# A change to a kernel

A Trainium2 kernel in Tile for eight cores. Each change is traced through the code before it is run; then its result is given, and at the end why.

## The inputs

From the reference program:

~~~python
D_MODEL = 1024
BATCH = 1
SEQ = 512
DEPTH = 2
GRID_W = 64
Q_BLOCK = 128
ROPE_THETA = 10000.0
EPS = 1e-6
N_HEADS_A = 8
N_KV_A = 2
GROUP_A = N_HEADS_A // N_KV_A
HEAD_DIM_A = 64
WIDTH_A = N_HEADS_A * HEAD_DIM_A
N_HEADS_B = 8
Q_LORA = 384
KV_LORA = 256
QK_NOPE = 64
QK_ROPE = 32
V_DIM_B = 64
WIDTH_B = N_HEADS_B * V_DIM_B
IN_SIZES = (WIDTH_A, N_KV_A * HEAD_DIM_A, N_KV_A * HEAD_DIM_A, Q_LORA, KV_LORA, QK_ROPE, D_MODEL, D_MODEL)
IN_COLS = sum(IN_SIZES)
N_MOD = 6
N_EXPERTS = 16
N_GROUPS = 4
EXPERTS_PER_GROUP = N_EXPERTS // N_GROUPS
TOP_K = 2
D_EXPERT = 512
MOE_BLOCK = 128
kernel_name = "hybrid_gqa_mla_grouped_moe_encoder"
_drawn_inputs = setup_float32
def setup_float32(seed: int = 0) -> dict:
    key = jax.random.key(0)
    ks = jax.random.split(key, 22)
    f32 = jnp.float32
    nrm = lambda k, shape, s: jax.random.normal(k, shape, f32) * s
    gain = lambda k, shape: 1.0 + 0.01 * jax.random.normal(k, shape, f32)
    return {
        "x": nrm(ks[0], (BATCH, SEQ, D_MODEL), 1.0),
        "c": nrm(ks[1], (BATCH, D_MODEL), 1.0),
        "w_ada": nrm(ks[2], (DEPTH, D_MODEL, N_MOD * D_MODEL), 0.5 * D_MODEL ** -0.5),
        "b_ada": nrm(ks[3], (DEPTH, N_MOD * D_MODEL), 0.01),
        "norm1": gain(ks[4], (DEPTH, D_MODEL)),
        "w_in": nrm(ks[5], (DEPTH, D_MODEL, IN_COLS), D_MODEL ** -0.5),
        "q_norm_a": gain(ks[6], (DEPTH, HEAD_DIM_A)),
        "k_norm_a": gain(ks[7], (DEPTH, HEAD_DIM_A)),
        "q_a_norm": gain(ks[8], (DEPTH, Q_LORA)),
        "kv_norm": gain(ks[9], (DEPTH, KV_LORA)),
        "w_q_b": nrm(ks[10], (DEPTH, Q_LORA, N_HEADS_B * (QK_NOPE + QK_ROPE)), Q_LORA ** -0.5),
        "w_kv_b": nrm(ks[11], (DEPTH, KV_LORA, N_HEADS_B * (QK_NOPE + V_DIM_B)), KV_LORA ** -0.5),
        "w_proj_a": nrm(ks[12], (DEPTH, WIDTH_A, D_MODEL), WIDTH_A ** -0.5),
        "w_proj_b": nrm(ks[13], (DEPTH, WIDTH_B, D_MODEL), WIDTH_B ** -0.5),
        "w_o": nrm(ks[14], (DEPTH, D_MODEL, D_MODEL), D_MODEL ** -0.5),
        "norm2": gain(ks[15], (DEPTH, D_MODEL)),
        "w_router": nrm(ks[16], (D_MODEL, N_EXPERTS), D_MODEL ** -0.5),
        "router_bias": nrm(ks[17], (N_EXPERTS,), 0.01),
        "w1": nrm(ks[18], (DEPTH, N_EXPERTS, D_MODEL, D_EXPERT), D_MODEL ** -0.5),
        "w3": nrm(ks[19], (DEPTH, N_EXPERTS, D_MODEL, D_EXPERT), D_MODEL ** -0.5),
        "w2": nrm(ks[20], (DEPTH, N_EXPERTS, D_EXPERT, D_MODEL), D_EXPERT ** -0.5),
        "norm_f": gain(ks[21], (D_MODEL,)),
    }
def setup_float32(seed=0):
    import zlib
    import numpy as np
    out = dict(_drawn_inputs(seed))
    spreads = {}
    factors = {'norm1': 5.885,
     'q_norm_a': 8.0,
     'k_norm_a': 8.0,
     'q_a_norm': 8.0,
     'kv_norm': 8.0,
     'norm_f': 5.486}
    for name, (base, spread) in spreads.items():
        noise = np.random.default_rng([zlib.crc32(name.encode()), seed]).standard_normal(out[name].shape)
        drawn = base * np.exp(spread * noise) if base else spread * noise
        out[name] = __import__('jax').numpy.asarray(drawn.astype(out[name].dtype))
    for name, factor in factors.items():
        out[name] = (out[name] * factor).astype(out[name].dtype)
    return out
def setup_inputs():
    return {k: jnp.asarray(v).astype(jnp.bfloat16) for k, v in setup_float32(0).items()}
~~~

## The kernel

This version passes the check below. Parts that the changes do not touch are left out, as marked.

~~~python
import numpy as np
import concourse.bass as bass
from concourse import mybir
BF, F16, F32, F32R = mybir.dt.bfloat16, mybir.dt.float16, mybir.dt.float32, mybir.dt.float32r
ALU, ACT, AX = mybir.AluOpType, mybir.ActivationFunctionType, mybir.AxisListType
G8 = [list(range(8))]
C8 = ("core_a", "core_b", "hbm")
EPS = 1e-6
def input_shard_spec():
    return {
        "x": (None, C8, None), "c": (None, C8), "w_ada": (None, C8, None),
        "w1": (None, C8, None, None), "w3": (None, C8, None, None), "w2": (None, C8, None, None),
    }
def rope_tables():
    row = np.repeat(np.arange(8, dtype=np.float32), 64)
    col = np.tile(np.arange(64, dtype=np.float32), 8)
    def cs(rot):
# ... lines 18 to 20 left out
        return np.cos(ang).T.astype(np.float32), np.sin(ang).T.astype(np.float32)
    ca, sa = cs(64)
    cb, sb = cs(32)
    ta = np.concatenate([ca, ca, -sa, sa], 0)
    tbr = np.concatenate([cb, cb, -sb, sb], 0)
    tb = np.concatenate([np.ones((64, 512), np.float32), tbr], 0) * np.float32(96.0 ** -0.5)
    tk = np.ascontiguousarray(tbr.reshape(64, 8, 64).transpose(1, 0, 2))
    return ta, tb.astype(np.float32), tk
def kernel(tc, ins, outs):
    nc = tc.nc
    out = outs[0]
    V, S, P, T, Y = nc.vector, nc.scalar, nc.gpsimd, nc.tensor, nc.sync
# ... lines 33 to 35 left out
        for j in range(2):
            sel_np[r, 2 * r + j, j, :] = 1.0
    d_ta = nc.inline_tensor(ta_np, name="ropea")
    d_tb = nc.inline_tensor(tb_np, name="ropeb")
    d_tk = nc.inline_tensor(tk_np, name="ropek")
    d_sel = nc.inline_tensor(sel_np, name="expsel")
    d_id = nc.inline_tensor(np.eye(128, dtype=np.float32), name="ident")
    pid = Y.partition_id()
    with tc.sbuf_pool(name="const", bufs=1) as cst, tc.sbuf_pool(name="wt", bufs=1) as wt, \
            tc.sbuf_pool(name="act", bufs=1) as act, tc.sbuf_pool(name="tmp", bufs=2) as tmp, \
# ... lines 46 to 132 stand in the diff
        V.tensor_copy(idh[:], id32[:])
        ones32 = cst.tile([128, 128], F32, name="ones32")
        V.memset(ones32[:], 1.0)
        ones = cst.tile([128, 128], F32R, name="ones")
        V.tensor_copy(ones[:], ones32[:])
        epsc = cst.tile([128, 1], F32, name="epsc")
# ... lines 139 to 147 stand in the diff
        rb32 = cst.tile([64, 16], F32, name="rb32")
        P.tensor_copy(rb32[:], rb[:])
        xT = act.tile([128, 8, 64], F32, name="xT")
        pt = bank((128, 8, 64), BF)
        for k in range(8):
            T.transpose(pt[:, k, :], xr[:, k * 128:(k + 1) * 128], idb[0:64, 0:64])
        V.tensor_copy(xT[:], pt[:])
        vec1 = cst.tile([128, 96], F32, name="vec1")
        pt = bank((128, 96), BF)
        T.transpose(pt[:], vr1[:], idb[0:96, 0:96])
        V.tensor_copy(vec1[:], pt[:])
        vec2 = cst.tile([128, 54], F32, name="vec2")
        pt = bank((128, 54), BF)
        T.transpose(pt[:], vr2[:], idb[0:54, 0:54])
        V.tensor_copy(vec2[:], pt[:])
        c32 = cst.tile([128, 1], F32, name="c32")
        V.tensor_copy(c32[:], crow[:])
        cth = cst.tile([128, 1], F32, name="cth")
        S.activation(cth[:], c32[:], ACT.Tanh, scale=0.5)
        cs = cst.tile([128, 1], F32, name="cs")
        V.scalar_tensor_tensor(cs[:], cth[:], 1.0, c32[:], ALU.add, ALU.mult)
        V.tensor_scalar(cs[:], cs[:], 0.5, None, ALU.mult)
        c2 = cst.tile([128, 2], F16, name="c2")
# ... lines 171 to 177 stand in the diff
                T.matmul(pm[:, j, :], wada[:, g // 48, (g % 48) * 128:(g % 48 + 1) * 128], c2[:], start=True, stop=True)
# ... lines 179 to 185 stand in the diff
        def mv(l, m):
            return mod[:, l * 48 + m * 8:l * 48 + m * 8 + 8]
        def norm_scale(nvec, sc, name):
            a = cst.tile([128, 8], F32, name=name)
            V.scalar_tensor_tensor(a[:], sc, 1.0, nvec, ALU.add, ALU.mult)
            return a
        def rstd_of(dst, src, inv_n):
            S.activation(dst, src, ACT.Ln, scale=inv_n, bias=epsc[:][0:dst.shape[0]])
            S.activation(dst, dst, ACT.Exp, scale=-0.5)
        def newton(r, v, inv_n, tag):
            t = tmp.tile([128, r.free_size()], F32, name="nw" + tag, tag=tag, bufs=5 if tag == "f2k" else 1)[0:r.shape[0]]
            if len(r.shape) == 3:
                t = t.rearrange("p (a b) -> p a b", a=r.shape[1])
            V.tensor_tensor(t, r, r, ALU.mult)
            V.tensor_tensor(t, t, v, ALU.mult)
# ... lines 201 to 206 stand in the diff
            for k in range(8):
# ... lines 208 to 214 stand in the diff
                    V.tensor_scalar(h[:, k, :], h[:, k, :], A[:, k:k + 1], None, ALU.mult)
# ... lines 216 to 223 stand in the diff
            h = layer_norm(A1, mv(l, 0))
            hl = act.tile([128, 2, 8, 64], F16, name="hl")
            V.tensor_copy(hl[:, 0], h[:])
# ... lines 227 to 233 stand in the diff
                for k in range(8):
                    for i in range(nt):
                        T.matmul(pl[0:m, s, :], w["lat"][:, k, s * 128:s * 128 + m], hl[:, i, k, :],
                                 start=(k == 0 and i == 0), stop=(k == 7 and i == nt - 1))
            FS, on = (F32, ones32) if two else (F32R, ones)
            sql = tmp.tile([128, 5, 64], F32, name="sql", bufs=1)[:].bitcast(FS)
            S.activation(sql, pl[:, 0:5, :], ACT.Square)
            latg = tmp.tile([128, 5, 64], F32, name="latg", bufs=1)
            for s in range(5):
                col = 44 + l * 3 + s if s < 3 else 50 + l * 2 + s - 3
                V.tensor_scalar(latg[:, s, :], pl[:, s, :], vec2[:, col:col + 1], None, ALU.mult)
            krp = tmp.tile([64, 64], F32, name="krp")
            V.tensor_tensor(krp[:], pl[0:64, 5, :], tkb[:], ALU.mult)
            pst = bank((128, 2, 64))
            for s in range(3):
                T.matmul(pst[:, 0, :], on[:], sql[:, s, :], start=(s == 0), stop=(s == 2))
            for s in range(2):
                T.matmul(pst[:, 1, :], on[:], sql[:, 3 + s, :], start=(s == 0), stop=(s == 1))
            rl = tmp.tile([128, 2, 64], F32, name="rl")
            S.activation(rl[:, 0, :], pst[:, 0, :], ACT.Ln, scale=1.0 / 384, bias=epsc[:])
            S.activation(rl[:, 1, :], pst[:, 1, :], ACT.Ln, scale=1.0 / 256, bias=epsc[:])
            S.activation(rl[:], rl[:], ACT.Exp, scale=-0.5)
            if two:
                newton(rl[:, 0], pst[:, 0], 1.0 / 384, "nwl")
                newton(rl[:, 1], pst[:, 1], 1.0 / 256, "nwl")
            V.tensor_tensor(latg[:, 0:3], latg[:, 0:3], rl[:, 0:1, :].to_broadcast([128, 3, 64]), ALU.mult)
            V.tensor_tensor(latg[:, 3:5], latg[:, 3:5], rl[:, 1:2, :].to_broadcast([128, 2, 64]), ALU.mult)
            ls = act.tile([128, 2, 6, 64], F16, name="ls")[:, 0:nt]
            P.memset(ls[0:64, :, 5, :], 0.0)
            kr = tmp.tile([32, 64], F32, name="kr")
            V.tensor_tensor(kr[:], krp[0:32], krp[32:64], ALU.add)
            V.tensor_copy(ls[:, 0, 0:5], latg[:])
            for q in (64, 96):
                V.tensor_copy(ls[q:q + 32, 0, 5, :], kr[:])
            if two:
                V.tensor_tensor(ls[:, 1, 0:5], latg[:], ls[:, 0, 0:5], ALU.subtract)
                krh = tmp.tile([32, 64], F16, name="krh")
                V.tensor_copy(krh[:], kr[:])
# ... lines 272 to 278 stand in the diff
                    for k in range(8):
                        T.matmul(b[:], wt_[:, k, :] if cols is None else wt_[:, k, cols, :], hT[i][:, k, :],
                                 start=(i == 0 and k == 0), stop=(i == nt - 1 and k == 7))
                return b
            def split(dst_hi, dst_lo, src):
# ... lines 284 to 326 stand in the diff
                for j in range(nt):
# ... lines 328 to 372 stand in the diff
                for k in range(3):
                    T.matmul(pqb[:], w["qb"][:, k, :], latT[:, i, k, :], start=(n == 0), stop=(n == 3 * nt - 1))
                    n += 1
            qb32 = tmp.tile([128, 512], F32, name="prk", tag="f2k", bufs=5)
            V.tensor_tensor(qb32[:], pqb[:], tb[:], ALU.mult)
            qb = [act.tile([128, 512], F16, name=f"qb{i}") for i in range(nt)]
            split(qb[0][:], qb[1][:] if two else None, qb32[:])
            pkb = bank((64, 512))
            n = 0
            for i in range(nt):
                for k in range(2):
                    T.matmul(pkb[:], w["kvb"][:, k, 0:64], latT[:, i, 3 + k, :], start=(n == 0), stop=(n == 2 * nt - 1))
                    n += 1
            kb = [act.tile([128, 512], F16, name=f"kb{i}") for i in range(nt)]
            split(kb[0][0:64], kb[1][0:64] if two else None, pkb[:])
            for i in range(nt):
                P.tensor_copy(kb[i][64:128], latT[64:128, i, 5, :])
            pvb = bank((128, 4, 64))
            for i in range(4):
                n = 0
                for j in range(nt):
                    for k in range(2):
# ... lines 395 to 419 stand in the diff
                for r in range(8):
                    for i in range(nt):
                        st = dict(start=(n == 0), stop=(n == 8 * nt - 1))
                        T.matmul(ya[:, m, :], w["p"][0:64, r, m * 128:(m + 1) * 128], orc[0:64, r, i, :], **st)
                        T.matmul(yb[:, m, :], w["p"][64:128, r, m * 128:(m + 1) * 128], orc[64:128, r, i, :], **st)
                        n += 1
            u = tmp.tile([128, 8, 64], F32, name="mu", tag="f2k", bufs=5)
            v = tmp.tile([128, 8, 64], F32, name="mvv", tag="f2k", bufs=5)
            V.scalar_tensor_tensor(u[:], gr[:, :, 0, :], 1.0, ya[:], ALU.add, ALU.mult)
            V.scalar_tensor_tensor(v[:], gr[:, :, 1, :], 1.0, yb[:], ALU.add, ALU.mult)
            V.tensor_tensor(u[:], u[:], v[:], ALU.add)
            mh = [act.tile([128, 8, 64], F16, name=f"mh{i}") for i in range(nt)]
            split(mh[0][:], mh[1][:] if two else None, u[:])
            g1 = cst.tile([128, 8], F32, name=f"g1_{l}")
            V.tensor_scalar(g1[:], mv(l, 2), 0.5, None, ALU.mult)
            po = bank((128, 8, 64))
            for m in range(8):
                n = 0
                for k in range(8):
                    for i in range(nt):
                        T.matmul(po[:, m, :], w["o"][:, k, m * 128:(m + 1) * 128], mh[i][:, k, :], start=(n == 0), stop=(n == 8 * nt - 1))
# ... lines 441 to 453 stand in the diff
            sm = lambda shape, nm: tmp.tile([64] + list(shape), F32, name="r_" + nm)
            sc = sm([16], "sc")
            S.activation(sc[:], pr[:], ACT.Tanh, scale=0.5)
            V.tensor_scalar(sc[:], sc[:], 0.5, 0.5, ALU.mult, ALU.add)
            bi = sm([4, 4], "bi")
            V.tensor_tensor(bi[:].rearrange("p g e -> p (g e)"), sc[:], rb32[:], ALU.add)
            hi, lo = sm([4, 2], "hi"), sm([4, 2], "lo")
            V.tensor_tensor(hi[:], bi[:, :, 0:2], bi[:, :, 2:4], ALU.max)
            V.tensor_tensor(lo[:], bi[:, :, 0:2], bi[:, :, 2:4], ALU.min)
            t1, s2, l2 = sm([4], "t1"), sm([4], "s2"), sm([4], "l2")
# ... lines 464 to 467 left out
            V.tensor_tensor(t1[:], t1[:], s2[:], ALU.add)
            gm = sm([1], "gm")
            V.tensor_reduce(gm[:], t1[:], AX.X, ALU.max)
            pen = sm([4], "pen")
            V.tensor_scalar(pen[:], t1[:], gm[:], 1.0, ALU.is_ge, ALU.subtract)
            V.tensor_scalar(pen[:], pen[:], 1e9, None, ALU.mult)
            mk = sm([4, 4], "mk")
            V.tensor_tensor(mk[:], bi[:], pen[:][:, :, None].to_broadcast([64, 4, 4]), ALU.add)
# ... lines 476 to 479 left out
            V.scalar_tensor_tensor(gt[:], mk2, t8[:, 1:2], sc[:], ALU.is_ge, ALU.mult)
            gsum = sm([1], "gsum")
            V.tensor_reduce(gsum[:], gt[:], AX.X, ALU.add)
            V.reciprocal(gsum[:], gsum[:])
            V.tensor_scalar(gt[:], gt[:], gsum[:], 0.5, ALU.mult, ALU.mult)
            pg = bank((16, 64))
            T.transpose(pg[:], gt[:], id32[0:64, 0:64])
# ... lines 487 to 489 left out
            exch([(gT[:].rearrange("e (r t) -> e r t", t=64), gl[:], dict(repeat="R e t -> S e R t"))])
            ac = act.tile([128, 8, 512], F16, name="hT1")
            for e in range(2):
                w1, w3, _ = ew[e]
                pge = bank()
                T.matmul(pge[:], sel[:, e, :], gT[:], start=True, stop=True)
                gb = tmp.tile([128, 512], F32, name="gb", tag="f2k", bufs=5)
                S.activation(gb[:], pge[:], ACT.Copy)
                for m in range(4):
                    h1, h3 = bank(), bank()
                    for ww, hh in ((w1, h1), (w3, h3)):
                        for k in range(8):
                            T.matmul(hh[:], ww[:, k, m * 128:(m + 1) * 128], hT[:, k, :], start=(k == 0), stop=(k == 7))
                    th = tmp.tile([128, 512], F32, name="th", tag="f2k", bufs=5)
                    S.activation(th[:], h1[:], ACT.Tanh, scale=0.5)
                    V.scalar_tensor_tensor(th[:], th[:], 1.0, h1[:], ALU.add, ALU.mult)
                    V.tensor_tensor(th[:], th[:], gb[:], ALU.mult)
                    V.tensor_tensor(ac[:, e * 4 + m, :], th[:], h3[:], ALU.mult)
            ys = act.tile([128, 2, 6, 512], F16, name="latT")[:].rearrange("p i s t -> p (i s) t")[:, 0:8]
            for m in range(8):
                py = bank()
                for e in range(2):
                    for k in range(4):
                        T.matmul(py[:], ew[e][2][:, k, m * 128:(m + 1) * 128], ac[:, e * 4 + k, :], start=(e == 0 and k == 0), stop=(e == 1 and k == 3))
                if m % 2:
                    S.activation(ys[:, m, :], py[:], ACT.Copy)
# ... lines 516 to 536 stand in the diff
        tm = act.tile([64, 8, 128], BF, name="tm")
        pt = bank((64, 8, 128), BF)
        for k in range(8):
            T.transpose(pt[:, k, :], hb[:, k, :], idb[:])
        V.tensor_copy(tm[:], pt[:])
        og = wt.tile([128, 8, 1024], BF, name="wp")[0:64]
        exch([(og[:], tm[:].rearrange("p a b -> p (a b)"), dict(repeat="R p c -> S p R c"))])
        Y.dma_start(out=out[0].rearrange("(r t) d -> t r d", t=64), in_=og[:])
~~~

## The check

Each version is built for the chip and then run in the instruction-level simulator with its race detector on. The run must end, and the outputs must be finite and agree with the reference within bounds. A version can fail by a data race, a semaphore race, a deadlock, NaN or inf, wrong values, a read of memory that it has not written, or a refusal by the build. The simulator fills memory that was never written with NaN and refuses most reads of bytes that still belong to an earlier tile. Tile gives a tile its slot at its first write; tiles of one tag take their slots in the order in which the code first writes them, while other ready work may be reordered; a deadlock over slots is found when the kernel is built. The race detector takes semaphore waits and drains, with what follows from them, as order. Queue order serves between TensorE's matmuls and transposes, except in the row-tile case below; on another engine it does not order a compute instruction's write after an earlier compute instruction's read, whatever the distance. It also counts as data races, when nothing orders them, two engines on one PSUM bank and 32-partition quadrant, reads included; two matmuls from different row tiles of one tiling mode into one bank and quadrant; and two Pool instructions in which different Q7 cores both read or both write the same 16 partitions, the cores being counted from each operand's start partition. A wait on an engine's compute instruction covers its earlier compute instructions. Most reads of SBUF or PSUM bytes last written under another tensor's name are refused, padding included.

## Change 1, to the kernel above

~~~diff
--- before.py
+++ after.py
@@ -46,87 +46,97 @@
             tc.psum_pool(name="ps", bufs=8) as ps:
         def bank(shape=(128, 512), dt=F32):
             return ps.tile(list(shape), dt, name="bank", tag="bank")
-        def exch(pairs):
+        marks = {}
+        def exch(pairs, mark=None):
             with tc.collective(replica_groups=G8, shared_outs=[o for o, _, _ in pairs], sems=len(pairs)) as cc:
+                waits = []
                 for (o, i, kw), sem in zip(pairs, cc.sems):
-                    inc = cc.remote_dma_broadcast_einops(o, i, remote_sem=sem, **kw)
+                    waits.append((sem, cc.remote_dma_broadcast_einops(o, i, remote_sem=sem, **kw), o))
+                if mark:
+                    marks[mark] = cc.last_trigger
+                for sem, inc, o in waits:
                     cc.wait_inc(sem, inc, acquire=[o])
-        S.preload_act_table_set("natural_log_exp_and_others")
+        def load(dst, src, after=None, eng=None):
+            i = (eng or Y).dma_start(out=dst, in_=src)
+            if after:
+                tc.add_manual_dep(i.ins, marks[after].ins.name,
+                                  mybir.DependencyInfo(mybir.DependencyClass.Sync, mybir.DependencyReason.DATA))
+        LNEXP, EXPTANH = "natural_log_exp_and_others", "exp_and_others"
+        S.preload_act_table_set(EXPTANH)
         xr = cst.tile([64, 1024], BF, name="xr")
         Y.dma_start(out=xr[:], in_=ins["x"][0])
         crow = cst.tile([128, 1], BF, name="crow")
-        Y.dma_start(out=crow[:], in_=ins["c"].rearrange("o p -> p o"))
+        S.dma_start(out=crow[:], in_=ins["c"].rearrange("o p -> p o"))
         wada = wt.tile([128, 12288], BF, name="ex", bufs=2)[:].rearrange("p (l c) -> p l c", l=2)
         Y.dma_start(out=wada[:, 0, 0:2048], in_=ins["w_ada"][0, :, 0:2048])
         id32 = cst.tile([128, 128], F32, name="id32")
-        Y.dma_start(out=id32[:], in_=d_id[:, :])
+        S.dma_start(out=id32[:], in_=d_id[:, :])
         vr1 = cst.tile([96, 128], BF, name="vr1")
-        Y.dma_start(out=vr1[:], in_=ins["b_ada"].rearrange("l (m p) -> (l m) p", p=128))
+        S.dma_start(out=vr1[:], in_=ins["b_ada"].rearrange("l (m p) -> (l m) p", p=128))
         vr2 = cst.tile([54, 128], BF, name="vr2")
-        Y.dma_start(out=vr2[0:16], in_=ins["norm1"].rearrange("l (m p) -> (l m) p", p=128))
-        Y.dma_start(out=vr2[16:32], in_=ins["norm2"].rearrange("l (m p) -> (l m) p", p=128))
-        Y.dma_start(out=vr2[32:40], in_=ins["norm_f"].rearrange("(m p) -> m p", p=128))
+        S.dma_start(out=vr2[0:16], in_=ins["norm1"].rearrange("l (m p) -> (l m) p", p=128))
+        S.dma_start(out=vr2[16:32], in_=ins["norm2"].rearrange("l (m p) -> (l m) p", p=128))
+        S.dma_start(out=vr2[32:40], in_=ins["norm_f"].rearrange("(m p) -> m p", p=128))
         for j, nm in ((40, "q_norm_a"), (42, "k_norm_a")):
-            Y.dma_start(out=vr2[j:j + 2, 0:64], in_=ins[nm][:, :])
-            Y.dma_start(out=vr2[j:j + 2, 64:96], in_=ins[nm][:, 32:64])
-            Y.dma_start(out=vr2[j:j + 2, 96:128], in_=ins[nm][:, 0:32])
-        Y.dma_start(out=vr2[44:50], in_=ins["q_a_norm"].rearrange("l (m p) -> (l m) p", p=128))
-        Y.dma_start(out=vr2[50:54], in_=ins["kv_norm"].rearrange("l (m p) -> (l m) p", p=128))
+            S.dma_start(out=vr2[j:j + 2, 0:64], in_=ins[nm][:, :])
+            S.dma_start(out=vr2[j:j + 2, 64:96], in_=ins[nm][:, 32:64])
+            S.dma_start(out=vr2[j:j + 2, 96:128], in_=ins[nm][:, 0:32])
+        S.dma_start(out=vr2[44:50], in_=ins["q_a_norm"].rearrange("l (m p) -> (l m) p", p=128))
+        S.dma_start(out=vr2[50:54], in_=ins["kv_norm"].rearrange("l (m p) -> (l m) p", p=128))
         tkb = cst.tile([64, 64], F32, name="tkb")
         Y.dma_start(out=tkb[:], in_=d_tk[bass.ds(pid, 1)].rearrange("o p t -> p (o t)"))
         ta = cst.tile([128, 512], F32, name="ta")
-        Y.dma_start(out=ta[:], in_=d_ta[:, :])
         tb = cst.tile([128, 512], F32, name="tb")
-        Y.dma_start(out=tb[:], in_=d_tb[:, :])
         sel = cst.tile([16, 2, 128], F32, name="sel")
-        Y.dma_start(out=sel[:], in_=d_sel[bass.ds(pid, 1)].rearrange("o e j m -> e (o j) m"))
         wr = cst.tile([128, 8, 16], BF, name="wr")
-        Y.dma_start(out=wr[:], in_=ins["w_router"].rearrange("(k p) e -> p k e", p=128))
+        S.dma_start(out=wr[:], in_=ins["w_router"].rearrange("(k p) e -> p k e", p=128))
         rb = cst.tile([64, 16], BF, name="rb")
-        Y.dma_start(out=rb[:], in_=ins["router_bias"][None, :].to_broadcast([64, 16]))
-        def mixer_weights(l):
-            w = {}
+        S.dma_start(out=rb[:], in_=ins["router_bias"][None, :].to_broadcast([64, 16]))
+        def mixer_weights(l, part, after=None):
+            w = W[l]
             wi = ins["w_in"][l].rearrange("(k p) c -> p k c", p=128)
-            wl = w["lat"] = wt.tile([128, 8, 704], BF, name="wlat")
-            Y.dma_start(out=wl[:, :, 0:672], in_=wi[:, :, 768:1440])
-            P.tensor_copy(wl[:, :, 672:688], wl[:, :, 656:672])
-            P.tensor_copy(wl[:, :, 688:704], wl[:, :, 640:656])
-            wq = w["q"] = wt.tile([128, 8, 128], BF, name="wq")
-            Y.dma_start(out=wq[:, :, 0:64], in_=wi[:, :, bass.ds(pid * 64, 64)])
-            wk = w["k"] = wt.tile([128, 8, 128], BF, name="wk")
-            Y.dma_start(out=wk[:, :, 0:64], in_=wi[:, :, bass.ds((pid // 4) * 64 + 512, 64)])
-            for a in (wq, wk):
-                P.tensor_copy(a[:, :, 64:96], a[:, :, 32:64])
-                P.tensor_copy(a[:, :, 96:128], a[:, :, 0:32])
-            wv = w["v"] = wt.tile([128, 8, 64], BF, name="wv")
-            Y.dma_start(out=wv[:], in_=wi[:, :, bass.ds((pid // 4) * 64 + 640, 64)])
-            wg = w["g"] = wt.tile([128, 8, 2, 128], BF, name="wg")
-            Y.dma_start(out=wg[:, :, 0, :], in_=wi[:, :, bass.ds(pid * 128 + 1440, 128)])
-            Y.dma_start(out=wg[:, :, 1, :], in_=wi[:, :, bass.ds(pid * 128 + 2464, 128)])
-            wqb = w["qb"] = wt.tile([128, 3, 128], BF, name="wqb")
-            Y.dma_start(out=wqb[:, :, 0:96], in_=ins["w_q_b"][l].rearrange("(k p) c -> p k c", p=128)[:, :, bass.ds(pid * 96, 96)])
-            P.tensor_copy(wqb[:, :, 96:112], wqb[:, :, 80:96])
-            P.tensor_copy(wqb[:, :, 112:128], wqb[:, :, 64:80])
-            wkv = w["kvb"] = wt.tile([128, 2, 128], BF, name="wkv")
-            Y.dma_start(out=wkv[:], in_=ins["w_kv_b"][l].rearrange("(k p) c -> p k c", p=128)[:, :, bass.ds(pid * 128, 128)])
-            wp = w["p"] = wt.tile([128, 8, 1024], BF, name="wp")
-            Y.dma_start(out=wp[0:64], in_=ins["w_proj_a"][l].rearrange("(r p) c -> p r c", p=64))
-            Y.dma_start(out=wp[64:128], in_=ins["w_proj_b"][l].rearrange("(r p) c -> p r c", p=64))
-            wo = w["o"] = wt.tile([128, 8, 1024], BF, name="wo")
-            Y.dma_start(out=wo[:], in_=ins["w_o"][l].rearrange("(k p) c -> p k c", p=128))
-            return w
-        def expert_weights(l, e):
-            t = wt.tile([128, 12288], BF, name="ex", bufs=2)
-            a = t[:, 0:4096].rearrange("p (k c) -> p k c", k=8)
-            b = t[:, 4096:8192].rearrange("p (k c) -> p k c", k=8)
-            c = t[:, 8192:12288].rearrange("p (k c) -> p k c", k=4)
-            Y.dma_start(out=a, in_=ins["w1"][l, e].rearrange("(k p) c -> p k c", p=128))
-            Y.dma_start(out=b, in_=ins["w3"][l, e].rearrange("(k p) c -> p k c", p=128))
-            Y.dma_start(out=c, in_=ins["w2"][l, e].rearrange("(k p) c -> p k c", p=128))
-            return a, b, c
-        W0 = mixer_weights(0)
-        Y.dma_start(out=wada[:, 0, 2048:6144], in_=ins["w_ada"][0, :, 2048:6144])
-        Y.dma_start(out=wada[:, 1, :], in_=ins["w_ada"][1])
+            if part == 0:
+                wk = w["k"] = wt.tile([128, 8, 128], BF, name="wk")
+                load(wk[:, :, 0:64], wi[:, :, bass.ds((pid // 4) * 64 + 512, 64)], after)
+                wq = w["q"] = wt.tile([128, 8, 128], BF, name="wq")
+                load(wq[:, :, 0:64], wi[:, :, bass.ds(pid * 64, 64)], after)
+                wv = w["v"] = wt.tile([128, 8, 64], BF, name="wv")
+                load(wv[:], wi[:, :, bass.ds((pid // 4) * 64 + 640, 64)], after)
+                for a in (wk, wq):
+                    P.tensor_copy(a[:, :, 64:96], a[:, :, 32:64])
+                    P.tensor_copy(a[:, :, 96:128], a[:, :, 0:32])
+            if part == 1:
+                wl = w["lat"] = wt.tile([128, 8, 704], BF, name="wlat")
+                load(wl[:, :, 0:672], wi[:, :, 768:1440], after)
+                P.tensor_copy(wl[:, :, 672:688], wl[:, :, 656:672])
+                P.tensor_copy(wl[:, :, 688:704], wl[:, :, 640:656])
+            if part == 2:
+                wg = w["g"] = wt.tile([128, 8, 2, 128], BF, name="wg")
+                load(wg[:, :, 0, :], wi[:, :, bass.ds(pid * 128 + 1440, 128)], after)
+                wqb = w["qb"] = wt.tile([128, 3, 128], BF, name="wqb")
+                load(wqb[:, :, 0:96], ins["w_q_b"][l].rearrange("(k p) c -> p k c", p=128)[:, :, bass.ds(pid * 96, 96)], after)
+                wkv = w["kvb"] = wt.tile([128, 2, 128], BF, name="wkv")
+                load(wkv[:], ins["w_kv_b"][l].rearrange("(k p) c -> p k c", p=128)[:, :, bass.ds(pid * 128, 128)], after)
+                load(wg[:, :, 1, :], wi[:, :, bass.ds(pid * 128 + 2464, 128)], after)
+                P.tensor_copy(wqb[:, :, 96:112], wqb[:, :, 80:96])
+                P.tensor_copy(wqb[:, :, 112:128], wqb[:, :, 64:80])
+            if part == 3:
+                wp = w["p"] = wt.tile([128, 8, 1024], BF, name="wp")
+                load(wp[0:64], ins["w_proj_a"][l].rearrange("(r p) c -> p r c", p=64), after)
+                load(wp[64:128], ins["w_proj_b"][l].rearrange("(r p) c -> p r c", p=64), after)
+            if part == 4:
+                wo = w["o"] = wt.tile([128, 8, 1024], BF, name="wo")
+                for h in range(2):
+                    load(wo[:, 4 * h:4 * h + 4], ins["w_o"][l].rearrange("(k p) c -> p k c", p=128)[:, 4 * h:4 * h + 4], after)
+        def expert_weights(l, e, part, after=None):
+            if part == 0:
+                t = wt.tile([128, 12288], BF, name="ex", bufs=2)
+                EW[l][e] = (t[:, 0:4096].rearrange("p (k c) -> p k c", k=8), t[:, 4096:8192].rearrange("p (k c) -> p k c", k=8),
+                            t[:, 8192:12288].rearrange("p (k c) -> p k c", k=4))
+            load(EW[l][e][part], ins[("w1", "w3", "w2")[part]][l, e].rearrange("(k p) c -> p k c", p=128), after)
+        W, EW = [{}, {}], [{}, {}]
+        mixer_weights(0, 0)
+        load(ta[:], d_ta[:, :])
         idb = cst.tile([128, 128], BF, name="idb")
         V.tensor_copy(idb[:], id32[:])
         idh = cst.tile([128, 128], F16, name="idh")
@@ -139,9 +149,9 @@
         V.memset(epsc[:], EPS)
         vca = cst.tile([128, 4, 2, 128], F16, name="vca")
         vcb = cst.tile([128, 4, 2, 128], F16, name="vcb")
-        P.memset(vca[:, :, 0, 64:128], 1.0)
+        P.memset(vca[:, :, 0, 64:128], 0.0)
         P.memset(vca[:, :, 1, 64:128], 0.0)
-        P.memset(vcb[:, :, 0, 0:64], 1.0)
+        P.memset(vcb[:, :, 0, 0:64], 0.0)
         P.memset(vcb[:, :, 1, 0:64], 0.0)
         wr32 = cst.tile([128, 8, 16], F32, name="wr32")
         P.tensor_copy(wr32[:], wr[:])
@@ -171,7 +181,7 @@
         V.tensor_copy(c2[:, 0:1], cs[:])
         V.tensor_tensor(c2[:, 1:2], cs[:], c2[:, 0:1], ALU.subtract)
         mod = cst.tile([128, 96], F32, name="mod")
-        def mod_piece(l0, j0, n):
+        def mod_piece(l0, j0, n, mark=None):
             pm = bank((128, n, 2))
             for j in range(n):
                 g = l0 * 48 + j0 + j
@@ -179,7 +189,7 @@
             mp = cst.tile([128, n], F32, name=f"mp{l0}_{j0}")
             V.tensor_reduce(mp[:], pm[:], AX.X, ALU.add)
             mr = cst.tile([128, 8, n], F32, name=f"mr{l0}_{j0}")
-            exch([(mr[:], mp[:], dict(repeat="R p c -> S p R c"))])
+            exch([(mr[:], mp[:], dict(repeat="R p c -> S p R c"))], mark)
             g = l0 * 48 + j0
             V.tensor_reduce(mod[:, g:g + n], mr[:].rearrange("p r c -> p c r"), AX.X, ALU.add)
             V.tensor_tensor(mod[:, g:g + n], mod[:, g:g + n], vec1[:, g:g + n], ALU.add)
@@ -201,6 +211,7 @@
             V.tensor_scalar(t, t, -0.5 * inv_n, 1.5, ALU.mult, ALU.add)
             V.tensor_tensor(r, r, t, ALU.mult)
         def layer_norm(A, B):
+            S.preload_act_table_set(LNEXP)
             sq = tmp.tile([128, 8, 64], F32R, name="sq", bufs=1)
             S.activation(sq[:], xT[:], ACT.Square)
             pb = bank((128, 64))
@@ -208,7 +219,7 @@
                 T.matmul(pb[:], ones[:], sq[:, k, :], start=(k == 0), stop=(k == 7))
             rs = tmp.tile([128, 64], F32, name="rs")
             rstd_of(rs[:], pb[:], 1.0 / 1024)
-            h = tmp.tile([128, 8, 64], F32, name="hn")
+            h = tmp.tile([128, 8, 64], F32, name="hn", bufs=1)
             V.tensor_tensor(h[:], xT[:], rs[:][:, None, :].to_broadcast([128, 8, 64]), ALU.mult)
             for k in range(8):
                 if B is None:
@@ -216,8 +227,9 @@
                 else:
                     V.tensor_scalar(h[:, k, :], h[:, k, :], A[:, k:k + 1], B[:, k:k + 1], ALU.mult, ALU.add)
             return h
-        mod_piece(0, 0, 16)
-        def mixer(l, w):
+        mod_piece(0, 0, 16, "mod")
+        mixer_weights(0, 1, "mod")
+        def mixer(l, w, hook):
             two = l == 0
             nt = 2 if two else 1
             A1 = norm_scale(vec2[:, l * 8:l * 8 + 8], mv(l, 1), f"A1_{l}")
@@ -227,7 +239,8 @@
             if two:
                 V.tensor_tensor(hl[:, 1], h[:], hl[:, 0], ALU.subtract)
             hT = [act.tile([128, 8, 512], F16, name=f"hT{i}") for i in range(nt)]
-            exch([(hT[i][:].rearrange("p k (r t) -> p k r t", t=64), hl[:, i], dict(repeat="R p k t -> S p k R t")) for i in range(nt)])
+            exch([(hT[i][:].rearrange("p k (r t) -> p k r t", t=64), hl[:, i], dict(repeat="R p k t -> S p k R t")) for i in range(nt)], f"h{l}")
+            hook("h")
             pl = bank((128, 6, 64))
             for s in range(6):
                 m = 128 if s < 5 else 64
@@ -272,7 +285,8 @@
                 for q in (64, 96):
                     V.tensor_tensor(ls[q:q + 32, 1, 5, :], kr[:], krh[:], ALU.subtract)
             latT = act.tile([128, 2, 6, 512], F16, name="latT")[:, 0:nt]
-            exch([(latT[:].rearrange("p i s (r t) -> p i s r t", t=64), ls[:], dict(repeat="R p i s t -> S p i s R t"))])
+            exch([(latT[:].rearrange("p i s (r t) -> p i s r t", t=64), ls[:], dict(repeat="R p i s t -> S p i s R t"))], f"lat{l}")
+            hook("lat")
             def proj(wt_, cols=None):
                 b = bank()
                 for i in range(nt):
@@ -284,43 +298,44 @@
                 V.tensor_copy(dst_hi, src)
                 if two:
                     V.tensor_tensor(dst_lo, src, dst_hi, ALU.subtract)
+            def colbcast(cols, pairs):
+                b = bank()
+                for i in range(4):
+                    wv_ = tmp.tile([128, 128], F32, name="wcol")
+                    for (p0, p1, c) in pairs:
+                        V.tensor_scalar(wv_[:, p0:p1], ones32[:, p0:p1], cols[:, i, c:c + 1], None, ALU.mult)
+                    T.matmul(b[0:pairs[-1][1], i * 128:(i + 1) * 128], wv_[:, 0:pairs[-1][1]], id32[:], start=True, stop=True)
+                return b
+            def head_rstd(sq, name):
+                pst_ = bank((128, 4, 2))
+                for i in range(4):
+                    T.matmul(pst_[:, i, :], sq[:, i * 128:(i + 1) * 128], on[:, 0:2], start=True, stop=True)
+                r = tmp.tile([128, 4, 1], F32, name=name)
+                rstd_of(r[:], pst_[:, :, 0:1], 1.0 / 128)
+                if two:
+                    newton(r[:, :, 0], pst_[:, :, 0], 1.0 / 128, "nwq")
+                return r
             pk = proj(w["k"])
             sqk = tmp.tile([128, 512], F32, name="sqk", tag="f2k", bufs=5)[:].bitcast(FS)
             S.activation(sqk, pk[:], ACT.Square)
             prk = tmp.tile([128, 512], F32, name="prk", tag="f2k", bufs=5)
             V.scalar_tensor_tensor(prk[:], pk[:], vec2[:, 42 + l:43 + l], ta[:], ALU.mult, ALU.mult)
-            pks = bank()
-            T.matmul(pks[:], on[:], sqk, start=True, stop=True)
-            rk = tmp.tile([64, 512], F32, name="rk", tag="f2k", bufs=5)
-            rstd_of(rk[:], pks[0:64], 1.0 / 128)
-            if two:
-                newton(rk[:], pks[0:64], 1.0 / 128, "f2k")
+            pq = proj(w["q"])
+            rkc = head_rstd(sqk, "rkc")
             ks = tmp.tile([64, 512], F32, name="ks", tag="f2k", bufs=5)
             V.tensor_tensor(ks[:], prk[0:64], prk[64:128], ALU.add)
-            V.tensor_tensor(ks[:], ks[:], rk[:], ALU.mult)
+            sqq = tmp.tile([128, 512], F32, name="sqk", tag="f2k", bufs=5)[:].bitcast(FS)
+            S.activation(sqq, pq[:], ACT.Square)
+            prq = tmp.tile([128, 512], F32, name="prk", tag="f2k", bufs=5)
+            V.scalar_tensor_tensor(prq[:], pq[:], vec2[:, 40 + l:41 + l], ta[:], ALU.mult, ALU.mult)
+            rkb = colbcast(rkc, [(0, 64, 0)])
+            V.tensor_tensor(ks[:], ks[:], rkb[0:64], ALU.mult)
             kah = act.tile([128, 512], F16, name="kah")
             kal = act.tile([128, 512], F16, name="kal") if two else None
             split(kah[0:64], kal[0:64] if two else None, ks[:])
             if two:
                 P.tensor_copy(kah[64:128], kah[0:64])
                 P.tensor_copy(kal[64:128], kal[0:64])
-            pq = proj(w["q"])
-            sqq = tmp.tile([128, 512], F32, name="sqk", tag="f2k", bufs=5)[:].bitcast(FS)
-            S.activation(sqq, pq[:], ACT.Square)
-            prq = tmp.tile([128, 512], F32, name="prk", tag="f2k", bufs=5)
-            V.scalar_tensor_tensor(prq[:], pq[:], vec2[:, 40 + l:41 + l], ta[:], ALU.mult, ALU.mult)
-            pqs = bank((128, 4, 2))
-            for i in range(4):
-                T.matmul(pqs[:, i, :], sqq[:, i * 128:(i + 1) * 128], on[:, 0:2], start=True, stop=True)
-            rq = tmp.tile([128, 4], F32, name="rq")
-            rstd_of(rq[:], pqs[:, :, 0], 1.0 / 128)
-            if two:
-                newton(rq[:], pqs[:, :, 0], 1.0 / 128, "nwq")
-            V.tensor_scalar(rq[:], rq[:], 0.125, None, ALU.mult)
-            qs = tmp.tile([64, 512], F32, name="ks", tag="f2k", bufs=5)
-            V.tensor_tensor(qs[:], prq[0:64], prq[64:128], ALU.add)
-            qa = act.tile([128, 512], F16, name="qa")
-            split(qa[0:64], qa[64:128], qs[:])
             pv = bank((128, 4, 64))
             for i in range(4):
                 n = 0
@@ -328,45 +343,18 @@
                     for k in range(8):
                         T.matmul(pv[:, i, :], hT[j][:, k, i * 128:(i + 1) * 128], w["v"][:, k, :], start=(n == 0), stop=(n == 8 * nt - 1))
                         n += 1
+            rqc = head_rstd(sqq, "rqc")
+            rq = tmp.tile([128, 4], F32, name="rq")
+            V.tensor_scalar(rq[:], rqc[:, :, 0], 0.125, None, ALU.mult)
+            qs = tmp.tile([64, 512], F32, name="ks", tag="f2k", bufs=5)
+            V.tensor_tensor(qs[:], prq[0:64], prq[64:128], ALU.add)
+            qa = act.tile([128, 512], F16, name="qa")
+            split(qa[0:64], qa[64:128], qs[:])
             split(vca[:, :, 0, 0:64], vca[:, :, 1, 0:64], pv[:])
-            osd = act.tile([128, 2, 512], F16, name="osd")[:, 0:nt]
-            def attention(hh, score, scale_bias, vc):
-                O = bank()
-                for i in range(4):
-                    s = bank()
-                    score(s, i)
-                    nb, sc = scale_bias(s, i)
-                    p = tmp.tile([128, 512], F16, name="pexp")
-                    S.activation(p[:], s[:], ACT.Exp, bias=nb, scale=sc)
-                    pt = bank((128, 4, 128), F16)
-                    for j in range(4):
-                        T.transpose(pt[:, j, :], p[:, j * 128:(j + 1) * 128], idh[:])
-                    pT = tmp.tile([128, 4, 128], F16, name="pT")
-                    V.tensor_copy(pT[:], pt[:])
-                    n = 0
-                    for j in range(4):
-                        for t in range(nt):
-                            T.matmul(O[:, i * 128:(i + 1) * 128], vc[:, j, t, :], pT[:, j, :], start=(n == 0), stop=(n == 4 * nt - 1))
-                            n += 1
-                o0, s0 = (0, 64) if hh == 0 else (64, 0)
-                ri = tmp.tile([128, 512], F32, name="ri", tag="f2k", bufs=5)
-                S.activation(ri[o0:o0 + 64], O[s0:s0 + 64], ACT.Ln)
-                S.activation(ri[o0:o0 + 64], ri[o0:o0 + 64], ACT.Exp, scale=-1.0)
-                V.tensor_tensor(ri[o0:o0 + 64], O[o0:o0 + 64], ri[o0:o0 + 64], ALU.mult)
-                split(osd[o0:o0 + 64, 0, :], osd[o0:o0 + 64, 1, :] if two else None, ri[o0:o0 + 64])
-            def score_a(s, i):
-                if two:
-                    T.matmul(s[:], qa[:, i * 128:(i + 1) * 128], kah[:], start=True, stop=False)
-                    T.matmul(s[:], qa[:, i * 128:(i + 1) * 128], kal[:], start=False, stop=True)
-                else:
-                    T.matmul(s[:], qa[0:64, i * 128:(i + 1) * 128], kah[0:64], start=True, stop=True)
-            def sb_a(s, i):
-                m = tmp.tile([128, 1], F32, name="mx")
-                V.tensor_reduce(m[:], s[:], AX.X, ALU.max)
-                nb = tmp.tile([128, 1], F32, name="nb")
-                V.scalar_tensor_tensor(nb[:], m[:], -1.0, rq[:, i:i + 1], ALU.mult, ALU.mult)
-                return nb[:], rq[:, i:i + 1]
-            attention(0, score_a, sb_a, vca)
+            gsr = act.tile([128, 8, 8, 64], F16, name="gsr")[:].rearrange("p a b t -> p (a b t)").bitcast(F32)
+            gs = gsr[:, 0:1024].rearrange("p (c t) -> p c t", c=2)
+            gr = gsr[:, 1024:2048].rearrange("p (r c t) -> p r c t", r=8, c=2)
+            pg0 = proj(w["g"], 0)
             pqb = bank()
             n = 0
             for i in range(nt):
@@ -395,25 +383,73 @@
                         T.matmul(pvb[:, i, :], latT[:, j, 3 + k, i * 128:(i + 1) * 128], w["kvb"][:, k, 64:128], start=(n == 0), stop=(n == 2 * nt - 1))
                         n += 1
             split(vcb[:, :, 0, 64:128], vcb[:, :, 1, 64:128], pvb[:])
-            def score_b(s, i):
+            pg1 = proj(w["g"], 1)
+            S.preload_act_table_set(EXPTANH)
+            for c, b in enumerate((pg0, pg1)):
+                S.activation(gs[:, c, :], b[:], ACT.Tanh, scale=0.5)
+            exch([(gr, gs, dict(rearrange="R p c (S t) -> S p R c t"))])
+            osd = act.tile([128, 2, 512], F16, name="osd")[:, 0:nt]
+            sums = tmp.tile([128, 4, 2], F32, name="sums")
+            st_, pp, pts = {}, {}, {}
+            O = []
+            def unit_s(u):
+                hh, i = u // 4, u % 4
                 q = slice(i * 128, (i + 1) * 128)
-                pr = [(0, 0), (1, 0), (0, 1)] if two else [(0, 0)]
-                for n, (a, b) in enumerate(pr):
-                    T.matmul(s[:], qb[a][:, q], kb[b][:], start=(n == 0), stop=(n == len(pr) - 1))
-            def sb_b(s, i):
-                m = tmp.tile([128, 1], F32, name="mx")
-                V.tensor_reduce(m[:], s[:], AX.X, ALU.max, negate=True)
-                return m[:], 1.0
-            attention(1, score_b, sb_b, vcb)
-            gsr = act.tile([128, 8, 8, 64], F16, name="gsr")[:].rearrange("p a b t -> p (a b t)").bitcast(F32)
-            gs = gsr[:, 0:1024].rearrange("p (c t) -> p c t", c=2)
-            for c in range(2):
-                b = proj(w["g"], c)
-                S.activation(gs[:, c, :], b[:], ACT.Tanh, scale=0.5)
-            gr = gsr[:, 1024:2048].rearrange("p (r c t) -> p r c t", r=8, c=2)
-            exch([(gr[:], gs[:], dict(rearrange="R p c (S t) -> S p R c t"))])
+                b = st_[u] = bank()
+                if hh == 0 and two:
+                    ops = [(qa[:, q], kah[:]), (qa[:, q], kal[:])]
+                elif hh == 0:
+                    ops = [(qa[0:64, q], kah[0:64])]
+                else:
+                    ops = [(qb[a][:, q], kb[c][:]) for a, c in ([(0, 0), (1, 0), (0, 1)] if two else [(0, 0)])]
+                for n, (a, c) in enumerate(ops):
+                    T.matmul(b[:], a, c, start=(n == 0), stop=(n == len(ops) - 1))
+                m = tmp.tile([128, 1], F32, name="mx", bufs=4)
+                V.tensor_reduce(m[:], b[:], AX.X, ALU.max, negate=True)
+                sc = 1.0
+                if hh == 0:
+                    sc = rq[:, i:i + 1]
+                    m2 = tmp.tile([128, 1], F32, name="nb", bufs=4)
+                    V.tensor_tensor(m2[:], m[:], sc, ALU.mult)
+                    m = m2
+                p = pp[u] = tmp.tile([128, 512], F16, name="pexp", bufs=3)
+                S.activation(p[:], b[:], ACT.Exp, bias=m[:], scale=sc, accum_out=sums[:, i, hh:hh + 1])
+            def unit_t(u):
+                pt = bank((128, 4, 128), F16)
+                for j in range(4):
+                    T.transpose(pt[:, j, :], pp[u][:, j * 128:(j + 1) * 128], idh[:])
+                t = pts[u] = tmp.tile([128, 4, 128], F16, name="pT")
+                V.tensor_copy(t[:], pt[:])
+            def unit_v(u):
+                hh, i = u // 4, u % 4
+                if i == 0:
+                    O.append(bank())
+                vc = (vca, vcb)[hh]
+                n = 0
+                for j in range(4):
+                    for t in range(nt):
+                        T.matmul(O[hh][:, i * 128:(i + 1) * 128], vc[:, j, t, :], pts[u][:, j, :],
+                                 start=(n == 0), stop=(n == 4 * nt - 1))
+                        n += 1
+            for u in range(10):
+                if u < 8:
+                    unit_s(u)
+                if 1 <= u < 9:
+                    unit_t(u - 1)
+                if u >= 2:
+                    unit_v(u - 2)
+            rs_ = tmp.tile([128, 4, 2], F32, name="rsum")
+            V.reciprocal(rs_[:], sums[:])
+            rb_ = colbcast(rs_, [(0, 64, 0), (64, 128, 1)])
+            rbs = tmp.tile([128, 512], F32, name="ri", tag="f2k", bufs=5)
+            S.activation(rbs[:], rb_[:], ACT.Copy)
+            for hh in range(2):
+                o = slice(64 * hh, 64 * hh + 64)
+                V.tensor_tensor(rbs[o], O[hh][o], rbs[o], ALU.mult)
+            split(osd[:, 0, :], osd[:, 1, :] if two else None, rbs[:])
             orc = act.tile([128, 8, 2, 64], F16, name="orc")[:, :, 0:nt]
-            exch([(orc[:], osd[:], dict(rearrange="R p i (S t) -> S p R i t"))])
+            exch([(orc[:], osd[:], dict(rearrange="R p i (S t) -> S p R i t"))], f"o{l}")
+            hook("o")
             ya, yb = bank((128, 8, 64)), bank((128, 8, 64))
             for m in range(8):
                 n = 0
@@ -441,13 +477,15 @@
                         n += 1
             for m in range(8):
                 V.scalar_tensor_tensor(xT[:, m, :], po[:, m, :], g1[:, m:m + 1], xT[:, m, :], ALU.mult, ALU.add)
-        def moe(l, ew):
+        def moe(l, ew, hook):
             A2 = norm_scale(vec2[:, 16 + l * 8:24 + l * 8], mv(l, 4), f"A2_{l}")
             h = layer_norm(A2, mv(l, 3))
             hl = act.tile([128, 2, 8, 64], F16, name="hl")
             V.tensor_copy(hl[:, 0], h[:])
             hT = act.tile([128, 8, 512], F16, name="hT0")
-            exch([(hT[:].rearrange("p k (r t) -> p k r t", t=64), hl[:, 0], dict(repeat="R p k t -> S p k R t"))])
+            exch([(hT[:].rearrange("p k (r t) -> p k r t", t=64), hl[:, 0], dict(repeat="R p k t -> S p k R t"))], f"h2{l}")
+            hook("h2")
+            S.preload_act_table_set(EXPTANH)
             pr = bank((64, 16))
             for k in range(8):
                 T.matmul(pr[:], h[:, k, :], wr32[:, k, :], start=(k == 0), stop=(k == 7))
@@ -516,21 +554,53 @@
                 else:
                     V.tensor_copy(ys[:, m, :], py[:])
             yr = act.tile([128, 8, 8, 64], F16, name="gsr")
-            exch([(yr[:], ys[:], dict(rearrange="R p k (S t) -> S p R k t"))])
+            exch([(yr[:], ys[:], dict(rearrange="R p k (S t) -> S p R k t"))], f"y{l}")
+            hook("y")
             pz = bank((128, 8, 64))
             for r in range(8):
                 T.matmul(pz[:], idh[:], yr[:, r], start=(r == 0), stop=(r == 7))
             g2 = mv(l, 5)
             for m in range(8):
                 V.scalar_tensor_tensor(xT[:, m, :], pz[:, m, :], g2[:, m:m + 1], xT[:, m, :], ALU.mult, ALU.add)
-        E0 = [expert_weights(0, e) for e in range(2)]
-        mod_piece(0, 16, 80)
-        mixer(0, W0)
-        W1 = mixer_weights(1)
-        moe(0, E0)
-        E1 = [expert_weights(1, e) for e in range(2)]
-        mixer(1, W1)
-        moe(1, E1)
+        def hooks(l, after):
+            tag = after + str(l)
+            def do(n):
+                if l == 0 and n == "h":
+                    load(tb[:], d_tb[:, :], tag)
+                    mixer_weights(0, 2, tag)
+                if l == 0 and n == "lat":
+                    load(wada[:, 0, 2048:6144], ins["w_ada"][0, :, 2048:6144], tag)
+                    load(wada[:, 1, 0:3072], ins["w_ada"][1, :, 0:3072], tag)
+                    load(wada[:, 1, 3072:6144], ins["w_ada"][1, :, 3072:6144], tag)
+                    mixer_weights(0, 3, tag)
+                    mixer_weights(0, 4, tag)
+                    load(sel[:], d_sel[bass.ds(pid, 1)].rearrange("o e j m -> e (o j) m"), tag)
+                    expert_weights(0, 0, 0, tag)
+                if l == 0 and n == "o":
+                    expert_weights(0, 0, 1, tag)
+                    expert_weights(0, 0, 2, tag)
+                    mod_piece(0, 16, 80)
+                if l == 0 and n == "h2":
+                    for p in range(3):
+                        expert_weights(0, 1, p, tag)
+                    for p in range(4):
+                        mixer_weights(1, p, tag)
+                if l == 0 and n == "y":
+                    pass
+                if l == 1 and n == "h":
+                    mixer_weights(1, 4, tag)
+                if l == 1 and n == "lat":
+                    for e in range(2):
+                        for p in range(2):
+                            expert_weights(1, e, p, tag)
+                if l == 1 and n == "o":
+                    for e in range(2):
+                        expert_weights(1, e, 2, tag)
+            do(after)
+        mixer(0, W[0], lambda n: hooks(0, n))
+        moe(0, EW[0], lambda n: hooks(0, n))
+        mixer(1, W[1], lambda n: hooks(1, n))
+        moe(1, EW[1], lambda n: hooks(1, n))
         hf = layer_norm(vec2[:, 32:40], None)
         hb = act.tile([128, 8, 64], BF, name="hb")
         V.tensor_copy(hb[:], hf[:])
~~~

### Trace

1. Diff in order.
 - `exch`: all broadcasts first, then the waits; `marks[mark] = cc.last_trigger`.
 - `load`: a DMA with an optional Sync edge to a mark.
 - Startup DMAs move to the S queue; `ta`, `tb`, `sel` load later; EXPTANH is preloaded.
 - `mixer_weights` (tags wk, wq, wv, wlat, wg, wqb, wkv, wp, wo) and `expert_weights` (tag `ex`, 2 slots) are split into parts.
 - `vca`/`vcb` ones columns become 0.
 - `hn` gets bufs=1; LNEXP is preloaded in `layer_norm`.
 - `colbcast` and `head_rstd` replace `rk` and `pks`; proj q moves up; the gate moves before attention.
 - Attention becomes units s/t/v with `accum_out` into `sums`.
 - Hooks place the loads and `mod_piece(0, 16, 80)`.

2. `exch`. For hT in layer 0 there are two pairs with `sems=len(pairs)`, so sems 0 and 1. Can one wait be met by the other's increments? Each tuple carries its own `sem` and `inc`, and `cc.wait_inc(sem, inc, acquire=[o])` acquires that tuple's output. The sources `hl[:, 0]` and `hl[:, 1]` are written before either broadcast. No value is shared.

3. Marks. Tags are `after + str(l)`: "h0", "lat0", "o0", "h20", "h1", "lat1", "o1". They are set by `f"h{l}"`, `f"lat{l}"`, `f"o{l}"` and `f"h2{l}"`, each before its `hook(...)`. "mod" is set by `mod_piece(0, 0, 16, "mod")` before `mixer_weights(0, 1, "mod")`. Does a load wait on something behind it? Each load's manual edge, where it has one, is to an earlier trigger only. The Pool copies of wqb follow a load that follows trigger h0, so no cycle forms.

4. Weight availability. Layer 0: k, q, v at the start; lat after mod; g, qb, kvb at h; p and o at lat. First uses: `w["lat"]` after hook h, `w["k"]` after hook lat, `w["p"]` after hook o. Layer 1: parts 0 to 3 at h2 of layer 0, part 4 at h1, with `w["o"]` used later. `tb` is loaded at h0 and read at `qb32`; `sel` at lat0 and read in moe. Every reader follows its writer in program order, so Tile sees the dependency.

5. Tag `ex`. First writes run wada, EW00, EW01, EW10, EW11. EW00 takes slot 2 at lat0. EW01, at h2, needs wada released; wada's last readers are the matmuls of `mod_piece(0, 16, 80)` in hook o. Those read g = 16 to 95, that is `wada[:, 0, 2048:6144]` and all of layer 1, loaded at lat0 in three pieces. EW10 and EW11 start at lat1 and wait for the matmuls of moe 0. No release lies behind a DMA that waits for it.

6. Modulation timing. Mixer 0 first needs `mv(0, 0)` and `mv(0, 1)`, columns 0 to 15, from the first piece. `mv(0, 2)` is read for `g1`, after `hook("o")`. The hook's `pm` is 128 × 80 × 2 fp32, 640 bytes, inside a bank.

7. `head_rstd`. `sq[:, i*128:(i+1)*128]` is the stationary operand and `on[:, 0:2]` the moving one, so `pst_[:, i, :]` is [128 tokens, 2]: the sum over 128 partitions, with each of the 64 dims twice, hence 1/128. In layer 0 both are F32, in layer 1 both F32R. `newton` gets a [128, 4] view. Is the norm still applied to the right token in `ks`? In `colbcast`, `wv_[p, c] = cols[p]`, and against the identity, out[m, n] = cols[n] for block i. Token n of column block i gets its own factor. Only 0:64 of `wcol` is written, and only 0:64 is read.

8. Tag f2k, 5 slots. In mixer: sqk, prk, ks, sqq, prq fill five. The sixth, `qs`, needs a free one: sqk is last read by the `rkc` matmuls, which come earlier. Then qb32 and rbs follow after prk and ks are released. The removed `rk` and its newton temporaries lessen the demand.

9. PSUM, 8 banks. Held long: pg0 until Tanh. The sequence pk, pq, stats, rkb, pv, stats, pg0, pqb can hold eight at once; does the next, pkb, stall for ever? pk goes after `prk`, the stats after `rstd_of`, rkb after `ks`; none of these needs a later bank. In attention, u = 0 gives s0; u = 1 gives s1, t0; u = 2 gives s2, t1, O0; u = 6 adds O1; u = 9 does only v7. At most O0, O1 and a few s and pt banks are live. `pexp` has 3 slots with lifetime two trips; `pT` has 2, where t(u+2) needs v(u), issued a trip earlier. That rotates without a stall.

10. Values. O[0] rows 0:64 come from `vca[..., 0:64]`, O[1] rows 64:128 from `vcb[..., 64:128]`; the other columns are zero and unread. `sums[:, i, hh:hh+1]` gets all 8 columns before `V.reciprocal`. The Trainium skill's activation tables page says the accumulator output adds the fp32 results along the free dim, which is the row sum over 512 keys. The sum is taken before fp16 rounding of `p`, an error about 2^-11 per term. Bias is −max·rq with rq positive, so exponents are at most about 0. `colbcast(rs_, [(0,64,0),(64,128,1)])` puts head A's reciprocals in rows 0:64 and B's in 64:128. The orientation agrees with O.

11. Engine rules. `V.tensor_tensor(rbs[o], O[hh][o], rbs[o])` has one PSUM input, as the Trainium skill's PSUM page demands. `sums` is fp32. The four groups in O each finish before the next `start=True`, so a cleared bit harms no open sum. `unit_s` has V and then S reading one bank, but S needs `m` from V, so the reads are ordered.

12. Tables. Ln occurs after LNEXP; Tanh and Exp after EXPTANH. The Trainium skill says `exp_and_others` contains exp and tanh. The Tanh of `c32` also follows an EXPTANH preload, and the next Ln is in `layer_norm`. A table load can cost time, not values.

13. gsr. `gs` and `gr` share one tile; layer 1's first write must follow reads of `yr` from layer 0, and Tile's slot release plus `shared_outs` covers that. `gs` is now sent before attention and `gr` is read at `u` and `v`; nothing else of that tag is written between.

14. Space, bytes, with 32-byte rounding. wt: 49152 + 32768 + 11264 + 4096 + 1024 + 4096 + 768 + 512 = 103680. act about 60928 (`gT` assumed there). const about 19776. tmp about 27800, part in left-out lines. Total about 212200 against about 208 KiB. Is the growth too much? pexp +1024, wcol +1024, hn −2048, and about twelve small slots of 32 bytes, some 384. The margin is thin and the total cannot be closed, since router lines are left out; the printed sum stays under.

15. Weighing. No printed line yields an unordered access, an unwritten read or a cycle. The riskiest new access is the wada reads of the late `mod_piece`, closed by the three loads of hook lat; the riskiest resource is SBUF space, nearly offset by `hn` bufs=1. `cc.last_trigger` and a manual dependency without `reason` rest on the builder. The forecast is a pass, with space refusal the main alternative.

Verdict before the run: it passes the check (chance of passing: 75 in 100).

### Result

The version passed the check.

## Why change 1 passed

A near version read memory that it had not written, or went out of bounds:

~~~text
concourse.bass_interp.WorkerFailure: Worker process crashed during simulation: 1 (exit code 1), 2 (exit code 1), 3 (exit code 1), 4 (exit code 1), 5 (exit code 1), 6 (exit code 1), 7 (exit code 1), 8 (exit code 1)
Worker 1 raised RuntimeError: Attempt to read data for sbuf tensor wcol_499 (id: 71) accessed memory that's partially uninitialized
(The other workers' errors are in this exception's `raised`, and on stderr.)
~~~

From that version to this one:

~~~diff
--- before.py
+++ after.py
@@ -305,5 +305,5 @@
                     for (p0, p1, c) in pairs:
                         V.tensor_scalar(wv_[:, p0:p1], ones32[:, p0:p1], cols[:, i, c:c + 1], None, ALU.mult)
-                    T.matmul(b[:, i * 128:(i + 1) * 128], wv_[:], id32[:], start=True, stop=True)
+                    T.matmul(b[0:pairs[-1][1], i * 128:(i + 1) * 128], wv_[:, 0:pairs[-1][1]], id32[:], start=True, stop=True)
                 return b
             def head_rstd(sq, name):
@@ -423,5 +423,5 @@
             def unit_v(u):
                 hh, i = u // 4, u % 4
-                if u == 0:
+                if i == 0:
                     O.append(bank())
                 vc = (vca, vcb)[hh]
@@ -429,6 +429,6 @@
                 for j in range(4):
                     for t in range(nt):
-                        T.matmul(O[0][:, i * 128:(i + 1) * 128], vc[:, j, t, :], pts[u][:, j, :],
-                                 start=(hh == 0 and n == 0), stop=(hh == 1 and n == 4 * nt - 1), skip_group_check=True)
+                        T.matmul(O[hh][:, i * 128:(i + 1) * 128], vc[:, j, t, :], pts[u][:, j, :],
+                                 start=(n == 0), stop=(n == 4 * nt - 1))
                         n += 1
             for u in range(10):
@@ -444,5 +444,7 @@
             rbs = tmp.tile([128, 512], F32, name="ri", tag="f2k", bufs=5)
             S.activation(rbs[:], rb_[:], ACT.Copy)
-            V.tensor_tensor(rbs[:], O[0][:], rbs[:], ALU.mult)
+            for hh in range(2):
+                o = slice(64 * hh, 64 * hh + 64)
+                V.tensor_tensor(rbs[o], O[hh][o], rbs[o], ALU.mult)
             split(osd[:, 0, :], osd[:, 1, :] if two else None, rbs[:])
             orc = act.tile([128, 8, 2, 64], F16, name="orc")[:, :, 0:nt]
~~~

The near version broke at the first `colbcast` call, `rkb = colbcast(rkc, [(0, 64, 0)])`. Its one pair makes `V.tensor_scalar` write columns 0 to 63 of the 128-column tile `wcol`; columns 64 to 127 get no write. The second call, for `rs_`, has pairs up to 128 and fills the tile.

The near version's matmul took the whole `wv_[:]` as stationary operand. Its message, "Attempt to read data for sbuf tensor wcol_499 ... accessed memory that's partially uninitialized", names that tile. The message does not name the call; the `rkc` one is the reader, since only that call leaves columns unwritten. The passing line reads `wv_[:, 0:pairs[-1][1]]` into `b[0:pairs[-1][1], ...]`, here 0:64, exactly what was written.

The other lines that differ mend a second fault, which the near run stopped too early to show. It gathered both heads in the one bank `O[0]`, where the `start=True` of each head A block clears the written-bits of the whole bank. Head B's first matmul into blocks 0 to 2, which has no start, would then overwrite head A's sums there. The passing version gives each head its own bank, and each block's sum is finished before the next start.

The rule, that a matmul's read of unwritten bytes is refused, is the check's and the message's. The arithmetic stays right: a matmul computes lhsT.T @ rhs (the Trainium skill), so stationary column m gives only output row m, and the reader takes `rkb[0:64]`. By that rule the unwritten columns could reach only rows that nobody reads, so on a chip the near version's read would likely do no harm (not run).

The trace in hindsight. The forecast was right. Step 7 decided it: for the `rkc` call "only 0:64 is read" matches the 64 columns written. Step 15 nevertheless ranked the `wada` reads as the riskiest access, while the near run broke at `wcol`.

Step 12 is false in "Tanh and Exp after EXPTANH": the Exp of `rstd_of` and the Exp on `rl` run after the LNEXP preload in `layer_norm`; that set holds both exp and ln, so nothing breaks.

Step 9 is inexact in "the stats after `rstd_of`": in layer 0 `newton` still reads `pst_` after it, but needs no later bank. Step 10 is inexact in "zero and unread": the matmuls read all of `vc[:, j, t, :]`, so the zero columns must be written; only the rows of `O` that they give are unread.

Step 14 rested on left-out router lines and an assumed `gT`; the pass settles that the pools fit. It also settles that the builder accepts `cc.last_trigger` and the manual dependency of step 15, and that no slot deadlock arises under steps 5, 8 and 9.

To carry over. When a helper that writes a scratch tile through a list of column ranges is called with a list that covers only part of it, compare the columns written in each call with the columns its matmul reads, even if the extra output rows are never used.
